# Moving the duplication of K from the gpsimd DMA queue to the sync queue, with neighbouring loop and wait rearrangements

A Trainium2 kernel in raw Bass, reviewed for correctness before it was run.

## The reference

~~~python
import math
import jax, jax.numpy as jnp
from jax import lax
import numpy as np
D_MODEL = 1024
BATCH = 1
SEQ = 1024
DEPTH = 1
CHUNK = 64
Q_BLOCK = 128
N_HEADS_ATTN = 8
HEAD_DIM = 64
V_HEAD_DIM = 2 * HEAD_DIM
QK_WIDTH = N_HEADS_ATTN * 2 * HEAD_DIM
ATTN_WIDTH = N_HEADS_ATTN * V_HEAD_DIM
POOL_WINDOWS = (2, 4, 8, 16)
N_POOL_GROUPS = len(POOL_WINDOWS)
POOL_WIDTH = D_MODEL
POOL_GROUP_WIDTH = POOL_WIDTH // N_POOL_GROUPS
N_BRANCHES = 2
IN_WIDTH = 2 * QK_WIDTH + ATTN_WIDTH + POOL_WIDTH + N_BRANCHES * D_MODEL
D_FF = 4 * D_MODEL
NUM_BUCKETS = 32
MAX_DISTANCE = 128
NORM_EPS = 1e-6
SUBLN_EPS = 1e-5
NEG_INF = -1e30
kernel_name = "chunk_causal_diffattn_pool_gated_hybrid"
def rms_norm(x, g, eps=NORM_EPS):
    xf = x.astype(jnp.float32)
    y = xf * lax.rsqrt(jnp.mean(xf * xf, axis=-1, keepdims=True) + eps)
    return (y * g.astype(jnp.float32)).astype(x.dtype)
def t5_bucket(rel):
    nb = NUM_BUCKETS // 2
    max_exact = nb // 2
    bucket = (rel > 0).astype(jnp.int32) * nb
    n = jnp.abs(rel)
    n_f = jnp.maximum(n, 1).astype(jnp.float32)
    large = max_exact + (jnp.log(n_f / max_exact) / math.log(MAX_DISTANCE / max_exact)
                         * (nb - max_exact)).astype(jnp.int32)
    large = jnp.minimum(large, nb - 1)
    return bucket + jnp.where(n < max_exact, n, large)
def diff_attention(q, k, v, rel_table, lam):
    B, S = q.shape[0], q.shape[1]
    n_blk = S // Q_BLOCK
    q_blocks = jnp.moveaxis(q.reshape(B, n_blk, Q_BLOCK, N_HEADS_ATTN, 2, HEAD_DIM), 1, 0)
    k_pos = jnp.arange(S, dtype=jnp.int32)
    scale = HEAD_DIM ** -0.5
    def block(args):
        qb, bi = args
        q_pos = bi * Q_BLOCK + jnp.arange(Q_BLOCK, dtype=jnp.int32)
        s = jnp.einsum('bqhcd,bkhcd->bchqk', qb, k).astype(jnp.float32) * scale
        bias = rel_table[t5_bucket(k_pos[None, :] - q_pos[:, None])]
        bias = jnp.moveaxis(bias, -1, 0).astype(jnp.float32)
        visible = (k_pos[None, :] // CHUNK) <= (q_pos[:, None] // CHUNK)
        s = jnp.where(visible, s + bias, NEG_INF)
        p = jax.nn.softmax(s, axis=-1)
        a = (p[:, 0] - lam * p[:, 1]).astype(v.dtype)
        return jnp.einsum('bhqk,bkhe->bqhe', a, v)
    o = lax.map(block, (q_blocks, jnp.arange(n_blk, dtype=jnp.int32)))
    return jnp.moveaxis(o, 0, 1).reshape(B, S, N_HEADS_ATTN, V_HEAD_DIM)
def causal_window_mean(u, w):
    S = u.shape[1]
    c = jnp.cumsum(u.astype(jnp.float32), axis=1)
    c_pad = jnp.pad(c, ((0, 0), (w, 0), (0, 0)))
    window_sum = c_pad[:, w:] - c_pad[:, :S]
    count = jnp.minimum(jnp.arange(S, dtype=jnp.int32) + 1, w).astype(jnp.float32)
    return (window_sum / count[None, :, None]).astype(u.dtype)
def multiscale_pool(u, w_grp, scale):
    B, S = u.shape[0], u.shape[1]
    ug = u.reshape(B, S, N_POOL_GROUPS, POOL_GROUP_WIDTH)
    z = jnp.stack([causal_window_mean(ug[:, :, g], w) - ug[:, :, g]
                   for g, w in enumerate(POOL_WINDOWS)], axis=2)
    z = jnp.einsum('bsgc,gcd->bsgd', z, w_grp).reshape(B, S, POOL_WIDTH)
    return z * scale
def setup_inputs(seed: int = 0) -> dict:
    key = jax.random.key(seed)
    ks = jax.random.split(key, 20)
    f32 = jnp.float32
    nrm = lambda k, shape, s: jax.random.normal(k, shape, f32) * s
    return {
        "x": nrm(ks[0], (BATCH, SEQ, D_MODEL), 1.0),
        "ln_mix_g": 1.0 + nrm(ks[1], (DEPTH, D_MODEL), 0.02),
        "w_in": nrm(ks[2], (DEPTH, D_MODEL, IN_WIDTH), D_MODEL ** -0.5),
        "rel_bias_table": nrm(ks[3], (NUM_BUCKETS, N_HEADS_ATTN), 0.5),
        "lambda_q1": nrm(ks[4], (DEPTH, HEAD_DIM), 0.1),
        "lambda_k1": nrm(ks[5], (DEPTH, HEAD_DIM), 0.1),
        "lambda_q2": nrm(ks[6], (DEPTH, HEAD_DIM), 0.1),
        "lambda_k2": nrm(ks[7], (DEPTH, HEAD_DIM), 0.1),
        "subln_g": 1.0 + nrm(ks[8], (DEPTH, V_HEAD_DIM), 0.02),
        "w_proj_attn": nrm(ks[9], (DEPTH, ATTN_WIDTH, D_MODEL), ATTN_WIDTH ** -0.5),
        "w_pool_grp": nrm(ks[10], (DEPTH, N_POOL_GROUPS, POOL_GROUP_WIDTH, POOL_GROUP_WIDTH), POOL_GROUP_WIDTH ** -0.5),
        "pool_scale": 1.0 + nrm(ks[11], (DEPTH, POOL_WIDTH), 0.02),
        "w_proj_pool": nrm(ks[12], (DEPTH, POOL_WIDTH, D_MODEL), POOL_WIDTH ** -0.5),
        "w_out": nrm(ks[13], (DEPTH, D_MODEL, D_MODEL), D_MODEL ** -0.5),
        "ln_mlp_g": 1.0 + nrm(ks[14], (DEPTH, D_MODEL), 0.02),
        "w_mlp_up": nrm(ks[15], (DEPTH, D_MODEL, D_FF), D_MODEL ** -0.5),
        "w_mlp_down": nrm(ks[16], (DEPTH, D_FF, D_MODEL), D_FF ** -0.5),
        "ln_final_g": 1.0 + nrm(ks[17], (D_MODEL,), 0.02),
    }
def reference(x, ln_mix_g, w_in, rel_bias_table, lambda_q1, lambda_k1, lambda_q2, lambda_k2,
              subln_g, w_proj_attn, w_pool_grp, pool_scale, w_proj_pool, w_out,
              ln_mlp_g, w_mlp_up, w_mlp_down, ln_final_g):
    B, S = x.shape[0], x.shape[1]
    splits = [QK_WIDTH, 2 * QK_WIDTH, 2 * QK_WIDTH + ATTN_WIDTH,
              2 * QK_WIDTH + ATTN_WIDTH + POOL_WIDTH]
    for l in range(DEPTH):
        h = rms_norm(x, ln_mix_g[l])
        proj = h @ w_in[l]
        q, k, v, u, gate_logits = jnp.split(proj, splits, axis=-1)
        q = q.reshape(B, S, N_HEADS_ATTN, 2, HEAD_DIM)
        k = k.reshape(B, S, N_HEADS_ATTN, 2, HEAD_DIM)
        v = v.reshape(B, S, N_HEADS_ATTN, V_HEAD_DIM)
        lambda_init = 0.8 - 0.6 * math.exp(-0.3 * l)
        lam = (jnp.exp(jnp.sum(lambda_q1[l].astype(jnp.float32) * lambda_k1[l].astype(jnp.float32)))
               - jnp.exp(jnp.sum(lambda_q2[l].astype(jnp.float32) * lambda_k2[l].astype(jnp.float32)))
               + lambda_init)
        o = diff_attention(q, k, v, rel_bias_table, lam)
        o = rms_norm(o, subln_g[l], SUBLN_EPS) * (1.0 - lambda_init)
        y_attn = o.reshape(B, S, ATTN_WIDTH) @ w_proj_attn[l]
        y_pool = multiscale_pool(u, w_pool_grp[l], pool_scale[l]) @ w_proj_pool[l]
        g_attn, g_pool = jnp.split(jax.nn.sigmoid(gate_logits), N_BRANCHES, axis=-1)
        x = x + (g_attn * y_attn + g_pool * y_pool) @ w_out[l]
        h = rms_norm(x, ln_mlp_g[l])
        x = x + jnp.square(jax.nn.relu(h @ w_mlp_up[l])) @ w_mlp_down[l]
    return rms_norm(x, ln_final_g)
_drawn_inputs = setup_inputs
def setup_inputs(seed=0):
    import zlib
    import numpy as np
    out = dict(_drawn_inputs(seed))
    spreads = {}
    factors = {'ln_mix_g': 2.938,
     'lambda_k1': 4.504,
     'lambda_q2': 4.8,
     'subln_g': 53.491,
     'pool_scale': 17.472,
     'ln_mlp_g': 10.74,
     'ln_final_g': 8.198}
    for name, (base, spread) in spreads.items():
        noise = np.random.default_rng([zlib.crc32(name.encode()), seed]).standard_normal(out[name].shape)
        drawn = base * np.exp(spread * noise) if base else spread * noise
        out[name] = __import__('jax').numpy.asarray(drawn.astype(out[name].dtype))
    for name, factor in factors.items():
        out[name] = (out[name] * factor).astype(out[name].dtype)
    return out
~~~

## The kernel before

This version passed the check below.

Parts that the change does not touch are left out, as marked.

~~~python
import math
from contextlib import ExitStack
import numpy as np
import concourse.bass as bass
from concourse import mybir
F32 = mybir.dt.float32
F32R = mybir.dt.float32r
ALU = mybir.AluOpType
ACT = mybir.ActivationFunctionType
AX = mybir.AxisListType
P = 128
D = 1024
S = 1024
HEADS = 8
HD = 64
KC = D // P
TB = S // P
HALF = S // 2
CHUNK = 64
WINDOWS = (2, 4, 8, 16)
PAD = WINDOWS[-1]
FF_GROUPS = 4
EPS = 1e-6
SUB_EPS = 1e-5
LAMBDA_INIT = 0.8 - 0.6 * math.exp(0.0)
NEG = -1e30
REL = 3 * P - 1
BUCKETS = 32
FAR = 15
Q0, K0, V0, U0, GA0, GP0 = 0, D, 2 * D, 3 * D, 4 * D, 5 * D
POOL_ORDER = [("u", 0), ("u", 1), ("u", 2), ("u", 3), ("grp", 0), ("grp", 1), ("u", 4), ("u", 5),
              ("grp", 2), ("grp", 3), ("u", 6), ("u", 7), ("grp", 4), ("grp", 5), ("grp", 6), ("grp", 7)]
N_GATED = len(POOL_ORDER)
N_HEAD = N_GATED + 2 * KC
N_GA = N_HEAD + 3 * HEADS
N_YA = N_GA + KC
N_OUT = N_YA + KC
N_MLP = N_OUT + KC
N_ALL = N_MLP + FF_GROUPS * 2 * KC
TILE_MM = 2 * KC * 3
HALF_MM = KC * 3
FILL = [(6, 6, 0), (6, 0, 6), (6, 0, 6), (12, 0, 6), (12, 0, 6), (6, 6, 6), (6, 6, 6), (6, 6, 6), (6, 6, 6)]
assert sum(map(sum, FILL)) == 3 * TILE_MM
ROUNDS = 2 + sum(1 if i < 4 else 2 for i in range(TB))
# ... lines 45 to 64 left out
def build(nc, x, ln_mix_g, w_in, rel_bias_table, lambda_q1, lambda_k1, lambda_q2, lambda_k2,
# ... lines 66 to 76 left out
    bias_rows = nc.dram_tensor("bias_rows", [HEADS, P, REL + 1], F32, kind="Internal")
    pool_part = nc.dram_tensor("pool_part", [KC, P, S], F32, kind="Internal").ap()
    attn_gate = nc.dram_tensor("attn_gate", [KC, P, S], F32, kind="Internal").ap()
    attn_out = nc.dram_tensor("attn_out", [HEADS, P, S], F32, kind="Internal").ap()
    with ExitStack() as ctx:
        def sb(name, shape, dt=F32, scope=ctx):
            return scope.enter_context(nc.sbuf_tensor(name, shape, dt))
        def sem(name):
            return ctx.enter_context(nc.semaphore(name))
# ... lines 86 to 147 left out
        lin_ps = ctx.enter_context(nc.psum_tensor("lin_ps", [P, 2, HALF], F32))
        s_ps = ctx.enter_context(nc.psum_tensor("s_ps", [P, 2, S], F32))
        t_ps = ctx.enter_context(nc.psum_tensor("t_ps", [P, HALF], F32))
        o_ps = ctx.enter_context(nc.psum_tensor("o_ps", [P, HALF], F32))
# ... lines 152 to 154 left out
        lin_full = sem("lin_full")
        lin_free = sem("lin_free")
        consts_in = sem("consts_in")
        table_in = sem("table_in")
# ... lines 159 to 184 left out
        qk_hi = sem("qk_hi")
        k_dup_in = [sem("k_dup_in0"), sem("k_dup_in1")]
        probs_zeroed = sem("probs_zeroed")
        scores_full = sem("scores_full")
# ... lines 189 to 218 left out
        resid_lo = sem("resid_lo")
        sq_summed = sem("sq_summed")
        ms_full = sem("ms_full")
        rms_std = sem("rms_std")
# ... lines 223 to 232 left out
        out_stored = [sem("out_stored0"), sem("out_stored1")]
        def load_w(sp, n, s, src, kc=KC, first=False):
            if not first:
                sp.wait_ge(w_lo_ready, n - 1)
            sp.dma_start(w_raw[:, s, 0:kc], src).then_inc(w_landed[s], 16)
        def split_hi(act, n, s, use, kc=KC, first=False):
            act.wait_ge(w_landed[s], 16 * use)
            if not first:
                act.wait_ge(lin_full, 2 * n - 2)
            act.activation(w_hi[:, s, 0:kc], w_raw[:, s, 0:kc], ACT.Copy).then_inc(w_hi_ready, 1)
        def split_lo(dve, n, s, kc=KC):
            dve.wait_ge(w_hi_ready, n + 1)
            dve.tensor_tensor(w_lo[:, s, 0:kc], w_raw[:, s, 0:kc], w_hi[:, s, 0:kc].bitcast(F32),
                              ALU.subtract).then_inc(w_lo_ready, 1)
        def lin_chunk(pe, n, s, rhs, a, b, kc=KC, first=False, wait_rhs=None):
            for m in range(a, b):
                half, r = divmod(m, 3 * kc)
                k, part = divmod(r, 3)
                if m == 0:
                    pe.wait_ge(w_lo_ready, n + 1)
                if r == 0 and not first:
                    pe.wait_ge(lin_free, 2 * n + half - 1)
                if part == 0 and wait_rhs is not None:
                    wait_rhs(half, k)
                w = w_lo if part == 0 else w_hi
                ins = pe.matmul(lin_ps[:, half], w[:, s, k], rhs(1 if part == 1 else 0, k, half),
                                start=r == 0, stop=r == 3 * kc - 1)
                if r == 3 * kc - 1:
                    ins.then_inc(lin_full, 1)
        def pool_buf(c):
            return (c // 2 + 1) % 2
        def scores_of(i):
            return s_ps[:, i % 2].rearrange("p (m n) -> p m n", m=2) if i < 4 else s_ps
        def flat(ap):
            return ap.rearrange("p a n -> p (a n)")
        def halfcols(half):
            return slice(half * HALF, (half + 1) * HALF)
        def act1_rhs(hl, k, half):
            return act1[:, hl, k, halfcols(half)]
        def act2_rhs(hl, k, half):
            return act2[:, hl, k, halfcols(half)]
        def pooled_rhs(hl, k, half):
            return pooled[:, hl, k, halfcols(half)]
        def pool_tile_src(kind, c):
            if kind == "u":
                return w_in_v[:, :, U0 + c * P:U0 + (c + 1) * P]
            return w_grp[c // 2][:, :, (c % 2) * P:(c % 2 + 1) * P]
        def pool_kc(n):
            return 2 if n < N_GATED and POOL_ORDER[n][0] == "grp" else KC
        def qkv_src(kind, h):
            return w_in_v[:, :, bass.ds((Q0, K0, V0)[kind] + h * P, P)]
        block = ctx.enter_context(nc.Block())
        @block.sync
        def _(sp):
            for t in range(4):
                sp.dma_start(xt[:, t], x_rows[t]).then_inc(x_in[t], 16)
            for n, (kind, c) in enumerate(POOL_ORDER):
                load_w(sp, n, n % 2, pool_tile_src(kind, c), pool_kc(n), first=n < 2)
            with sp.Fori(0, KC) as c:
                load_w(sp, N_GATED + 2 * c, 0, w_in_v[:, :, bass.ds(GP0 + c * P, P)])
                load_w(sp, N_GATED + 2 * c + 1, 1, w_pp[:, :, bass.ds(c * P, P)])
            for kind in range(3):
                load_w(sp, N_HEAD + kind, (N_HEAD + kind) % 2, qkv_src(kind, 0))
            def load_head(h, parity):
                for kind in range(3):
                    load_w(sp, N_HEAD + 3 * h + kind, (N_HEAD + parity + kind) % 2, qkv_src(kind, h))
            with sp.Fori(0, HEADS // 2 - 1) as j:
                load_head(2 * j + 1, 1)
                load_head(2 * j + 2, 0)
            load_head(HEADS - 1, 1)
            for n0, w in ((N_GA, None), (N_YA, w_pa), (N_OUT, w_o)):
                with sp.Fori(0, KC // 2) as j:
                    for b in range(2):
                        col = (2 * j + b) * P
                        src = w_in_v[:, :, bass.ds(GA0 + col, P)] if w is None else w[:, :, bass.ds(col, P)]
                        load_w(sp, n0 + 2 * j + b, b, src)
            def load_group(g):
                for f in range(KC):
                    load_w(sp, N_MLP + 16 * g + f, f % 2, w_up[:, :, bass.ds((g * KC + f) * P, P)])
                for c in range(KC):
                    load_w(sp, N_MLP + 16 * g + KC + c, c % 2,
                           w_down[:, bass.ds(g * KC, KC), c * P:(c + 1) * P])
            with sp.Fori(0, FF_GROUPS - 1) as g:
                load_group(g)
            load_group(FF_GROUPS - 1)
            for t in range(TB):
                sp.wait_ge(y_ready, t + 1)
                sp.dma_start(out_rows[t], o_rows[:, t % 2]).then_inc(out_stored[t % 2], 16)
            sp.wait_ge(out_stored[0], 16 * TB // 2)
            sp.wait_ge(out_stored[1], 16 * TB // 2)
        @block.gpsimd
        def _(pool):
            pool.memset(primer[:, 0:6], 0.0).then_inc(primer_set, 1)
            pool.wait_ge(primer_set, 1)
            for m, one_ahead in enumerate((*merged_out, *o_stored, *ga_stored)):
                pool.dma_start(primer[0:1, 8 + m:9 + m], primer[0:1, m:m + 1]).then_inc(one_ahead, 16)
            pool.wait_ge(bias_copied, 1)
            pool.dma_start(bias_rows.ap(), bias_sb.rearrange("h (a n) -> h a n", a=1).to_broadcast([HEADS, P, REL + 1])).then_inc(bias_stored, 16)
            def store_merged(c, b):
                pool.wait_ge(lin_free, 2 * (N_GATED + 2 * c) + 4)
                pool.dma_start(pool_part[bass.ds(c, 1)].rearrange("a p n -> p (a n)"), merged[:, b])\
                    .then_inc(merged_out[b], 16)
            with pool.Fori(0, KC // 2) as j:
                for b in range(2):
                    store_merged(2 * j + b, b)
            pool.wait_ge(bias_stored, 16)
            pool.wait_ge(merged_out[0], 16 * (1 + KC // 2))
            pool.wait_ge(merged_out[1], 16 * (1 + KC // 2))
            shifted = bass.AP(bias_rows, P - 1, [[REL, P], [P * (REL + 1), HEADS], [1, 2 * P]])
            pool.dma_start(near[:, :, :], shifted).then_inc(near_in, 16)
            def dup_k(h, n_k, b):
                pool.wait_ge(lin_free, 2 * n_k + 2)
                pool.dma_start(k_dup[HD:P, b, :, 0], k_dup[0:HD, b, :, 0]).then_inc(k_dup_in[b], 16)
                pool.dma_start(k_dup[0:HD, b, :, 1], k_dup[HD:P, b, :, 1]).then_inc(k_dup_in[b], 16)
            def store_o(h, p):
                pool.wait_ge(o_staged, 4 * h + p + 1)
                pool.dma_start(attn_out[bass.ds(h, 1), :, p * 2 * P:(p + 1) * 2 * P].rearrange("a p n -> p (a n)"),
                               o_stage[:, p % 2]).then_inc(o_stored[p % 2], 16)
            def head(h, b, fill):
                for p in range(4):
                    if fill and p == 3:
                        dup_k(h + 1, N_HEAD + 3 * (h + 1) + 1, 1 - b)
                    store_o(h, p)
            dup_k(0, N_HEAD + 1, 0)
            with pool.Fori(0, HEADS // 2 - 1) as j:
                head(2 * j, 0, True)
                head(2 * j + 1, 1, True)
            head(HEADS - 2, 0, True)
            head(HEADS - 1, 1, False)
            for b in range(2):
                pool.wait_ge(o_stored[b], 16 * (1 + 2 * HEADS))
            for b in range(2):
                pool.dma_start(o_raw[:, b], attn_out[b]).then_inc(o_in[b], 16)
            def store_gate(c, b):
                pool.wait_ge(ga_ready, 2 * c + 2)
                pool.dma_start(attn_gate[bass.ds(c, 1)].rearrange("a p n -> p (a n)"), ga_out[:, b])\
                    .then_inc(ga_stored[b], 16)
            with pool.Fori(0, HEADS // 2 - 1) as j:
                for b in range(2):
                    store_gate(2 * j + b, b)
                    pool.wait_ge(o_lo, 2 * j + b + 1)
                    pool.dma_start(o_raw[:, b], attn_out[bass.ds(2 * j + b + 2, 1)].rearrange("a p n -> p (a n)"))\
                        .then_inc(o_in[b], 16)
            for b in range(2):
                store_gate(HEADS - 2 + b, b)
            def load_merge(c, b):
                for m, src in enumerate((attn_gate, pool_part)):
                    pool.dma_start(ga_mp[:, b, m], src[bass.ds(c, 1)].rearrange("a p n -> p (a n)"))\
                        .then_inc(ga_mp_in[b], 16)
            for b in range(2):
                pool.wait_ge(ga_stored[b], 16 * (1 + KC // 2))
            for b in range(2):
                load_merge(b, b)
            with pool.Fori(0, KC // 2 - 1) as j:
                for b in range(2):
                    pool.wait_ge(merge_lo, 2 * (2 * j + b) + 2)
                    load_merge(2 * j + b + 2, b)
            pool.wait_ge(merge_lo, 2 * KC)
            def load_x(c, b):
                pool.dma_start(x_blk[:, b], x_cols[:, :, bass.ds(c * P, P)]).then_inc(x_blk_in[b], 16)
            for b in range(2):
                load_x(b, b)
            with pool.Fori(0, KC // 2 - 1) as j:
                for b in range(2):
                    pool.wait_ge(x_turned, 2 * j + b + 1)
                    load_x(2 * j + b + 2, b)
            pool.wait_ge(ms_full, 1)
            pool.dma_start(g_fin[:, :], ln_final_g.rearrange("(a n) -> a n", a=1).to_broadcast([P, D]))\
                .then_inc(g_fin_in, 16)
        @block.scalar
        def _(act):
            for t in range(4, TB):
                act.dma_start(xt[:, t], x_rows[t]).then_inc(x_in[t], 16)
            act.dma_start(ident[:, :], identity).then_inc(consts_in, 16)
            act.dma_start(g_mix[:, :], ln_mix_g[0].rearrange("(k p) -> p k", p=P),
                          allow_slow_non_contiguous=True).then_inc(consts_in, 16)
            act.dma_start(table[:, :], rel_bias_table).then_inc(table_in, 16)
            act.dma_start(select[:, :], bias_select).then_inc(table_in, 16)
            act.dma_start(g_mlp[:, :], ln_mlp_g[0].rearrange("(k p) -> p k", p=P),
                          allow_slow_non_contiguous=True).then_inc(consts_in, 16)
            act.dma_start(g_pool[:, :], pool_scale[0].rearrange("(k p) -> p k", p=P),
                          allow_slow_non_contiguous=True).then_inc(consts_in, 16)
            act.dma_start(g_sub[:, :], subln_g[0].rearrange("(p a) -> p a", a=1)).then_inc(consts_in, 16)
            act.dma_start(inv_cnt[:, :], inv_count.to_broadcast([P, PAD])).then_inc(consts_in, 16)
            for m, lam in enumerate((lambda_q1, lambda_k1, lambda_q2, lambda_k2)):
                act.dma_start(lam_in[:, m], lam.to_broadcast([P, HD])).then_inc(consts_in, 16)
            act.wait_ge(ones_set, 2)
            def square(t):
# ... lines 421 to 432 left out
            act.wait_ge(consts_in, 16 * 10)
            split_hi(act, 0, 0, 1, first=True)
            for g in range(KC):
                turn_hi(g)
            for t in range(4, TB):
                square(t)
            split_hi(act, 1, 1, 1, first=True)
            for g in range(KC, 2 * KC):
                turn_hi(g)
# ... lines 442 to 444 left out
            for n, (kind, c) in enumerate(POOL_ORDER):
# ... lines 446 to 457 left out
                split_hi(act, n + 2, n % 2, n // 2 + 2, pool_kc(n + 2))
            with act.Fori(0, KC) as c:
                for half in range(2):
                    act.wait_ge(lin_full, 2 * (N_GATED + 2 * c) + half + 1)
                    act.activation(gate[:, halfcols(half)], lin_ps[:, half], ACT.Exp, scale=-1.0)\
                        .then_inc(gate_exp, 1)
                split_hi(act, N_GATED + 2 * c + 2, 0, N_GATED // 2 + c + 2)
                split_hi(act, N_GATED + 2 * c + 3, 1, N_GATED // 2 + c + 2)
            def qkv_hi(h, b, kind, half):
                if kind == 2:
                    return
                act.wait_ge(lin_full, 2 * (N_HEAD + 3 * h + kind) + half + 1)
                c = halfcols(half)
                top, low = (q_st[0:HD, b, 0, c], q_st[HD:P, b, 1, c]) if kind == 0 else \
                    (k_dup[0:HD, b, 0, 0, c], k_dup[HD:P, b, 0, 1, c])
                scale = HD ** -0.5 if kind == 0 else 1.0
                act.activation(top, lin_ps[0:HD, half], ACT.Copy, scale=scale)
                act.activation(low, lin_ps[HD:P, half], ACT.Copy, scale=scale).then_inc(qk_hi, 1)
            def qkv_events(j, b, a, z):
                for e in range(a // HALF_MM + 1, z // HALF_MM + 1):
                    kind, half = divmod(e - 1, 2)
                    qkv_hi(2 * j + b, b, kind, half)
                    if half == 1:
                        split_hi(act, N_HEAD + 3 * (2 * j + b) + kind + 2, (b + kind) % 2,
                                 3 * j + (N_HEAD + 3 * b + kind) // 2 + 2)
            def attention(j, b, fill):
                h = 2 * j + b
                done = 0
                for i in range(TB + 1):
# ... lines 487 to 508 left out
                    if i < TB:
                        act.wait_ge(coef_ready, TB * h + i + 1)
                        act.activation(probs[:, par, 1, 0:keys], probs[:, par, 1, 0:keys], ACT.Copy,
                                       scale=coef[:, par, 2:3]).then_inc(scaled_ready, 1)
                    if fill:
                        qkv_events(j + b, 1 - b, done, done + before + between + after)
                        done += before + between + after
            for kind in range(3):
                for half in range(2):
                    qkv_hi(0, 0, kind, half)
                n = N_HEAD + kind
                split_hi(act, n + 2, n % 2, n // 2 + 2)
            with act.Fori(0, HEADS // 2 - 1) as j:
                attention(j, 0, True)
                attention(j, 1, True)
            attention(HEADS // 2 - 1, 0, True)
            attention(HEADS // 2 - 1, 1, False)
            with act.Fori(0, KC // 2) as j:
                for b in range(2):
                    c = 2 * j + b
                    n = N_GA + c
                    act.wait_ge(o_in[b], 16 * (j + 1))
                    act.activation(o_sq[:, b], o_raw[:, b], ACT.Square).then_inc(o_squared, 1)
                    for half in range(2):
                        act.wait_ge(lin_full, 2 * n + half + 1)
                        act.wait_ge(ga_stored[b], 16 * j + 16)
                        act.activation(ga_out[:, b, halfcols(half)], lin_ps[:, half], ACT.Exp, scale=-1.0)\
                            .then_inc(ga_exp, 1)
                    split_hi(act, n + 2, b, N_GA // 2 + j + 2)
                    act.wait_ge(o_sums, c + 1)
                    act.activation(o_std[:, b], s_ps[:, b], ACT.Sqrt, scale=1.0 / P, bias=eps_col[:, 1:2])\
                        .then_inc(o_std_ready, 1)
                    act.wait_ge(o_normed, c + 1)
                    act.activation(act2[:, 0, bass.ds(c, 1)].rearrange("p a n -> p (a n)"), o_raw[:, b], ACT.Copy,
                                   scale=g_sub[:, 0:1]).then_inc(o_hi, 1)
            with act.Fori(0, KC // 2) as j:
                for b in range(2):
                    c = 2 * j + b
                    for half in range(2):
                        act.wait_ge(merge_ready, 2 * c + half + 1)
                        act.activation(act1[:, 0, bass.ds(c, 1), halfcols(half)].rearrange("p a n -> p (a n)"),
                                       ga_mp[:, b, 0, halfcols(half)], ACT.Copy).then_inc(merge_hi, 1)
                    split_hi(act, N_YA + c + 2, b, N_YA // 2 + j + 2)
            with act.Fori(0, KC // 2) as j:
                for b in range(2):
                    c = 2 * j + b
                    n = N_OUT + c
                    act.wait_ge(x_turned, c + 1)
                    act.activation(resid[:, bass.ds(c, 1)].rearrange("p a n -> p (a n)"), s_ps[:, b], ACT.Copy)\
                        .then_inc(x_copied, 1)
                    act.wait_ge(lin_free, 2 * n + 2)
                    act.activation(act2[:, 0, bass.ds(c, 1)].rearrange("p a n -> p (a n)"),
                                   resid[:, bass.ds(c, 1)].rearrange("p a n -> p (a n)"), ACT.Copy,
                                   scale=g_now[:, b:b + 1]).then_inc(resid_hi, 1)
                    act.wait_ge(sq_summed, c + 1)
                    act.activation(sq[:, :], resid[:, bass.ds(c, 1)].rearrange("p a n -> p (a n)"), ACT.Square)\
                        .then_inc(resid_sq, 1)
                    split_hi(act, n + 2, b, N_OUT // 2 + j + 2)
            act.wait_ge(ms_full, 1)
            act.activation(rms_bc, s_ps[:, 0], ACT.Sqrt, scale=1.0 / D, bias=eps_col[:, 0:1]).then_inc(rms_std, 1)
            def mlp_group(g, last):
                for f in range(KC):
                    n = N_MLP + 16 * g + f
                    for half in range(2):
                        act.wait_ge(hid_ready, 2 * (KC * g + f) + half + 1)
                        act.activation(act1[:, 0, f, halfcols(half)], hid[:, half], ACT.Copy).then_inc(hid_hi, 1)
                    split_hi(act, n + 2, f % 2, N_MLP // 2 + 8 * g + f // 2 + 2)
                for c in range(KC):
                    n = N_MLP + 16 * g + KC + c
                    if not (last and c >= KC - 2):
                        split_hi(act, n + 2, c % 2, N_MLP // 2 + 8 * g + KC // 2 + c // 2 + 2)
            with act.Fori(0, FF_GROUPS - 1) as g:
                mlp_group(g, False)
            mlp_group(FF_GROUPS - 1, True)
            for t in range(TB):
                act.wait_ge(y_turned, t + 1)
                act.activation(final[:, :], s_ps[:, t % 2], ACT.Square, accum_out=ssq[:, t:t + 1]).then_inc(y_ssq, 1)
                act.wait_ge(y_ssq, t + 1)
                act.activation(std[:, t:t + 1], ssq[:, t:t + 1], ACT.Sqrt, scale=1.0 / D,
                               bias=eps_col[:, 0:1]).then_inc(y_std, 1)
        @block.vector
        def _(dve):
            steps = Steps(dve_steps)
            dve.memset(eps_col[:, 0:1], EPS).then_inc(ones_set, 1)
            dve.memset(eps_col[:, 1:2], SUB_EPS).then_inc(ones_set, 1)
            dve.memset(ones[:, :], 1.0).then_inc(ones_set, 1)
            for b in range(2):
                dve.memset(u_pad[:, b, 0:PAD], 0.0).then_inc(zeros_set, 1)
            for m, one_ahead in enumerate((exp_ready, t_lo)):
                dve.memset(primer[:, 6 + m:7 + m], 0.0).then_inc(one_ahead, 1)
            def scale_x(t):
                dve.wait_ge(x_std, t + 1)
                steps.signal(dve.reciprocal(std[:, t:t + 1], std[:, t:t + 1]))
                steps.wait(dve)
                dve.tensor_scalar(xt[:, t], xt[:, t], std[:, t:t + 1], None, ALU.mult).then_inc(x_scaled, 1)
            def turn_lo(g):
                dve.wait_ge(xt_hi, g + 1)
                k = g % KC
                c = halfcols(g // KC)
                dve.scalar_tensor_tensor(act1[:, 1, k, c], s_ps[:, (g // 2) % 2, halfcols(g % 2)], g_mix[:, k:k + 1],
# ... lines 609 to 619 left out
            dve.wait_ge(bias_mm, 1)
            dve.tensor_copy(bias_sb[:, :], t_ps[0:HEADS, 0:REL + 1]).then_inc(bias_copied, 1)
            dve.wait_ge(consts_in, 16 * 10)
            for m in range(2):
# ... lines 624 to 633 left out
            for n, (kind, c) in enumerate(POOL_ORDER):
                if kind == "u":
                    b = c % 2
                    w = WINDOWS[c // 2]
                    for half in range(2):
                        dve.wait_ge(lin_full, 2 * n + half + 1)
                        dve.tensor_copy(u_pad[:, b, PAD + half * HALF:PAD + (half + 1) * HALF], lin_ps[:, half])\
                            .then_inc(lin_free, 1)
                    dve.wait_ge(lin_free, 2 * n + 2)
                    src, reach = u_pad[:, b], 1
                    level = 0
# ... lines 645 to 665 left out
                else:
                    for half in range(2):
                        dve.wait_ge(pooled_hi, 2 * c + half + 1)
                        dve.scalar_tensor_tensor(pooled[:, 1, c, halfcols(half)], lin_ps[:, half], g_pool[:, c:c + 1],
                                                 pooled[:, 0, c, halfcols(half)].bitcast(F32),
                                                 ALU.mult, ALU.subtract).then_inc(lin_free, 1)
                split_lo(dve, n + 2, n % 2, pool_kc(n + 2))
            with dve.Fori(0, KC // 2) as j:
                steps.enter(j, 4)
                for b in range(2):
                    c = 2 * j + b
                    n = N_GATED + 2 * c
                    for half in range(2):
                        dve.wait_ge(gate_exp, 2 * c + half + 1)
                        dve.tensor_scalar(gate[:, halfcols(half)], gate[:, halfcols(half)], 1.0, None, ALU.add)\
                            .then_inc(lin_free, 1)
                        dve.wait_ge(lin_free, 2 * n + half + 1)
                        steps.signal(dve.reciprocal(gate[:, halfcols(half)], gate[:, halfcols(half)]))
                    split_lo(dve, n + 2, 0)
                    dve.wait_ge(merged_out[b], 16 * j + 16)
                    steps.wait(dve)
                    for half in range(2):
                        dve.wait_ge(lin_full, 2 * n + 2 + half + 1)
                        dve.tensor_tensor(merged[:, b, halfcols(half)], lin_ps[:, half], gate[:, halfcols(half)],
                                          ALU.mult).then_inc(lin_free, 1)
                    split_lo(dve, n + 3, 1)
            steps.leave(KC // 2)
            dve.wait_ge(lin_free, 2 * N_HEAD)
            for hl in range(2):
                dve.memset(probs_t[:, hl, 0, 0:P].bitcast(F32), 0.0).then_inc(probs_zeroed, 1)
            def qkv_lo(h, b, kind, half):
                c = halfcols(half)
                if kind == 2:
                    dve.wait_ge(lin_full, 2 * (N_HEAD + 3 * h + kind) + half + 1)
                    dve.tensor_copy(v_feat[:, c], lin_ps[:, half]).then_inc(lin_free, 1)
                    return
                dve.wait_ge(qk_hi, 4 * h + 2 * kind + half + 1)
                if kind == 0:
                    dve.scalar_tensor_tensor(q_st[HD:P, b, 0, c], lin_ps[0:HD, half], HD ** -0.5,
                                             q_st[0:HD, b, 0, c].bitcast(F32), ALU.mult, ALU.subtract)
                    dve.scalar_tensor_tensor(q_st[0:HD, b, 1, c], lin_ps[HD:P, half], HD ** -0.5,
                                             q_st[HD:P, b, 1, c].bitcast(F32), ALU.mult, ALU.subtract)\
                        .then_inc(lin_free, 1)
                else:
                    dve.tensor_tensor(k_dup[0:HD, b, 1, 0, c], lin_ps[0:HD, half],
                                      k_dup[0:HD, b, 0, 0, c].bitcast(F32), ALU.subtract)
                    dve.tensor_tensor(k_dup[HD:P, b, 1, 1, c], lin_ps[HD:P, half],
                                      k_dup[HD:P, b, 0, 1, c].bitcast(F32), ALU.subtract).then_inc(lin_free, 1)
            def qkv_events(j, b, a, z):
                for e in range(a // HALF_MM + 1, z // HALF_MM + 1):
                    kind, half = divmod(e - 1, 2)
                    qkv_lo(2 * j + b, b, kind, half)
                    if half == 1:
                        split_lo(dve, N_HEAD + 3 * (2 * j + b) + kind + 2, (b + kind) % 2)
            def attention(j, b, fill):
                h = 2 * j + b
                done = 0
# ... lines 723 to 783 left out
            with dve.Fori(0, KC // 2) as j:
                steps.enter(j, 2)
                for b in range(2):
                    c = 2 * j + b
                    n = N_GA + c
                    for half in range(2):
                        dve.wait_ge(ga_exp, 2 * c + half + 1)
                        dve.tensor_scalar(ga_out[:, b, halfcols(half)], ga_out[:, b, halfcols(half)], 1.0, None,
                                          ALU.add).then_inc(lin_free, 1)
                        dve.wait_ge(lin_free, 2 * n + half + 1)
                        dve.reciprocal(ga_out[:, b, halfcols(half)], ga_out[:, b, halfcols(half)])\
                            .then_inc(ga_ready, 1)
# ... lines 796 to 805 left out
            with dve.Fori(0, KC // 2) as j:
                for b in range(2):
# ... lines 808 to 810 left out
                    for half in range(2):
                        cols = halfcols(half)
                        dve.wait_ge(lin_full, 2 * n + half + 1)
                        dve.tensor_tensor(ga_mp[:, b, 0, cols], lin_ps[:, half], ga_mp[:, b, 0, cols], ALU.mult)\
                            .then_inc(lin_free, 1)
                        dve.wait_ge(lin_free, 2 * n + half + 1)
                        dve.tensor_tensor(ga_mp[:, b, 0, cols], ga_mp[:, b, 0, cols], ga_mp[:, b, 1, cols], ALU.add)\
                            .then_inc(merge_ready, 1)
# ... lines 819 to 822 left out
                    split_lo(dve, n + 2, b)
            dve.memset(sq_sum[:, :], 0.0).then_inc(sq_summed, 1)
            with dve.Fori(0, KC // 2) as j:
                steps.enter(j, 2)
                for b in range(2):
# ... lines 828 to 832 left out
                    for half in range(2):
                        part = flat(resid[:, bass.ds(c, 1), halfcols(half)])
                        dve.wait_ge(lin_full, 2 * n + half + 1)
                        dve.tensor_tensor(part, lin_ps[:, half], part, ALU.add).then_inc(lin_free, 1)
                    dve.wait_ge(lin_free, 2 * n + 2)
                    steps.wait(dve)
                    dve.wait_ge(resid_hi, c + 1)
# ... lines 840 to 842 left out
                    dve.wait_ge(resid_sq, c + 1)
                    dve.wait_ge(sq_summed, c + 1)
                    dve.tensor_tensor(sq_sum[:, :], sq_sum[:, :], sq[:, :], ALU.add).then_inc(sq_summed, 1)
                    split_lo(dve, n + 2, b)
            steps.leave(KC // 2)
# ... lines 848 to 850 left out
            def mlp_group(g, last):
                for f in range(KC):
                    n = N_MLP + 16 * g + f
                    for half in range(2):
                        cols = halfcols(half)
                        dve.wait_ge(lin_full, 2 * n + half + 1)
                        dve.tensor_tensor(hid[:, half], lin_ps[:, half], rms_bc[:, cols], ALU.mult)\
                            .then_inc(lin_free, 1)
                        dve.wait_ge(lin_free, 2 * n + half + 1)
                        dve.scalar_tensor_tensor(hid[:, half], hid[:, half], 0.0, hid[:, half], ALU.max, ALU.mult)\
                            .then_inc(hid_ready, 1)
# ... lines 862 to 866 left out
                for c in range(KC):
                    n = N_MLP + 16 * g + KC + c
                    for half in range(2):
                        dve.wait_ge(lin_full, 2 * n + half + 1)
                        part = resid[:, c, halfcols(half)]
                        dve.tensor_tensor(part, lin_ps[:, half], part, ALU.add).then_inc(lin_free, 1)
                    if not (last and c >= KC - 2):
                        split_lo(dve, n + 2, c % 2)
# ... lines 875 to 887 left out
        def _(pe):
            pe.wait_ge(table_in, 32)
            pe.matmul(t_ps[0:HEADS, 0:REL + 1], table[:, :], select[:, :], start=True, stop=True).then_inc(bias_mm, 1)
            pe.wait_ge(consts_in, 16 * 10)
            def turn_x(g):
# ... lines 893 to 953 left out
            def values(h, p):
# ... lines 955 to 962 left out
                ins.then_inc(o_full, 1)
            def attention(j, b, fill):
                h = 2 * j + b
                done = 0
                for i in range(TB + 1):
                    if i < TB:
                        if i == 0:
                            pe.wait_ge(lin_free, 2 * (N_HEAD + 3 * h) + 4)
                            pe.wait_ge(k_dup_in[b], 32 * (j + 1))
                        scores(h, b, i)
                    before, between, after = FILL[i] if fill else (0, 0, 0)
# ... lines 974 to 976 left out
                    for r in range(rounds):
# ... lines 978 to 980 left out
                        if i == 0:
                            if r == 0:
                                pe.wait_ge(lin_free, 2 * (N_HEAD + 3 * h) + 6)
                            turn_v(h, r)
                        else:
# ... lines 986 to 999 left out
            with pe.Fori(0, KC // 2) as j:
                for b in range(2):
# ... lines 1002 to 1007 left out
                    ins.then_inc(o_sums, 1)
            pe.wait_ge(o_lo, HEADS)
            with pe.Fori(0, KC // 2) as j:
                for b in range(2):
                    lin_chunk(pe, N_YA + 2 * j + b, b, act2_rhs, 0, TILE_MM)
            pe.wait_ge(merge_lo, 2 * KC)
            with pe.Fori(0, KC // 2) as j:
                for b in range(2):
# ... lines 1016 to 1020 left out
                    lin_chunk(pe, N_OUT + c, b, act1_rhs, 0, TILE_MM)
            pe.wait_ge(sq_summed, KC + 1)
            for half in range(2):
                ins = pe.matmul(s_ps[:, 0, halfcols(half)], ones[:, :], sq_sum[:, halfcols(half)],
# ... lines 1025 to 1037 left out
            for t in range(TB):
                if t >= 2:
                    pe.wait_ge(y_ready, t - 1)
                if t == 0:
                    pe.wait_ge(lin_free, 2 * N_ALL)
                for k in range(KC):
                    ins = pe.transpose(s_ps[:, t % 2, k * P:(k + 1) * P], resid[:, k, t * P:(t + 1) * P], ident[:, :])
                ins.then_inc(y_turned, 1)
_INS = ["x", "ln_mix_g", "w_in", "rel_bias_table", "lambda_q1", "lambda_k1", "lambda_q2", "lambda_k2",
# ... lines 1047 to 1060 left out
def kernel(**inputs):
# ... lines 1062 to 1065 left out
    for name, a in [(k, np.ascontiguousarray(inputs[k])) for k in _INS] + list(shape_constants().items()):
        arrays[f"in_{name}"] = a
        args.append(nc.dram_tensor(f"in_{name}", a.shape, mybir.dt.from_np(a.dtype), kind="ExternalInput").ap())
    out = nc.dram_tensor("out_0", (1, S, D), F32, kind="ExternalOutput").ap()
# ... lines 1070 to 1073 left out
~~~

## The change

The copies that put each K component on both partition halves now go out from the sync engine beside the weight loads, as plain F32 byte copies. The gpsimd queue is left with a simple store loop over the heads. The loads of the gated pool phase run two chunks per loop trip. The scalar engine takes its `sq_summed` wait ahead of the residual's high-part write, so that the square follows without another wait.

~~~diff
--- before.py
+++ after.py
@@ -287,20 +287,30 @@
             for t in range(4):
                 sp.dma_start(xt[:, t], x_rows[t]).then_inc(x_in[t], 16)
             for n, (kind, c) in enumerate(POOL_ORDER):
                 load_w(sp, n, n % 2, pool_tile_src(kind, c), pool_kc(n), first=n < 2)
-            with sp.Fori(0, KC) as c:
-                load_w(sp, N_GATED + 2 * c, 0, w_in_v[:, :, bass.ds(GP0 + c * P, P)])
-                load_w(sp, N_GATED + 2 * c + 1, 1, w_pp[:, :, bass.ds(c * P, P)])
+            with sp.Fori(0, KC // 2) as j:
+                for b in range(2):
+                    c = 2 * j + b
+                    load_w(sp, N_GATED + 2 * c, 0, w_in_v[:, :, bass.ds(GP0 + c * P, P)])
+                    load_w(sp, N_GATED + 2 * c + 1, 1, w_pp[:, :, bass.ds((c + 1) * P - P, P)])
             for kind in range(3):
                 load_w(sp, N_HEAD + kind, (N_HEAD + kind) % 2, qkv_src(kind, 0))
             def load_head(h, parity):
                 for kind in range(3):
                     load_w(sp, N_HEAD + 3 * h + kind, (N_HEAD + parity + kind) % 2, qkv_src(kind, h))
+            def dup_k(h, b):
+                sp.wait_ge(lin_free, 2 * (N_HEAD + 3 * h + 1) + 2)
+                sp.dma_start(k_dup[HD:P, b, :, 0].bitcast(F32), k_dup[0:HD, b, :, 0].bitcast(F32)).then_inc(k_dup_in[b], 16)
+                sp.dma_start(k_dup[0:HD, b, :, 1].bitcast(F32), k_dup[HD:P, b, :, 1].bitcast(F32)).then_inc(k_dup_in[b], 16)
             with sp.Fori(0, HEADS // 2 - 1) as j:
                 load_head(2 * j + 1, 1)
+                dup_k(2 * j, 0)
                 load_head(2 * j + 2, 0)
+                dup_k(2 * j + 1, 1)
             load_head(HEADS - 1, 1)
+            dup_k(HEADS - 2, 0)
+            dup_k(HEADS - 1, 1)
             for n0, w in ((N_GA, None), (N_YA, w_pa), (N_OUT, w_o)):
                 with sp.Fori(0, KC // 2) as j:
                     for b in range(2):
                         col = (2 * j + b) * P
@@ -339,27 +349,15 @@
             pool.wait_ge(merged_out[0], 16 * (1 + KC // 2))
             pool.wait_ge(merged_out[1], 16 * (1 + KC // 2))
             shifted = bass.AP(bias_rows, P - 1, [[REL, P], [P * (REL + 1), HEADS], [1, 2 * P]])
             pool.dma_start(near[:, :, :], shifted).then_inc(near_in, 16)
-            def dup_k(h, n_k, b):
-                pool.wait_ge(lin_free, 2 * n_k + 2)
-                pool.dma_start(k_dup[HD:P, b, :, 0], k_dup[0:HD, b, :, 0]).then_inc(k_dup_in[b], 16)
-                pool.dma_start(k_dup[0:HD, b, :, 1], k_dup[HD:P, b, :, 1]).then_inc(k_dup_in[b], 16)
             def store_o(h, p):
                 pool.wait_ge(o_staged, 4 * h + p + 1)
                 pool.dma_start(attn_out[bass.ds(h, 1), :, p * 2 * P:(p + 1) * 2 * P].rearrange("a p n -> p (a n)"),
                                o_stage[:, p % 2]).then_inc(o_stored[p % 2], 16)
-            def head(h, b, fill):
+            with pool.Fori(0, HEADS) as h:
                 for p in range(4):
-                    if fill and p == 3:
-                        dup_k(h + 1, N_HEAD + 3 * (h + 1) + 1, 1 - b)
                     store_o(h, p)
-            dup_k(0, N_HEAD + 1, 0)
-            with pool.Fori(0, HEADS // 2 - 1) as j:
-                head(2 * j, 0, True)
-                head(2 * j + 1, 1, True)
-            head(HEADS - 2, 0, True)
-            head(HEADS - 1, 1, False)
             for b in range(2):
                 pool.wait_ge(o_stored[b], 16 * (1 + 2 * HEADS))
             for b in range(2):
                 pool.dma_start(o_raw[:, b], attn_out[b]).then_inc(o_in[b], 16)
@@ -555,13 +553,13 @@
                     n = N_OUT + c
                     act.wait_ge(x_turned, c + 1)
                     act.activation(resid[:, bass.ds(c, 1)].rearrange("p a n -> p (a n)"), s_ps[:, b], ACT.Copy)\
                         .then_inc(x_copied, 1)
+                    act.wait_ge(sq_summed, c + 1)
                     act.wait_ge(lin_free, 2 * n + 2)
                     act.activation(act2[:, 0, bass.ds(c, 1)].rearrange("p a n -> p (a n)"),
                                    resid[:, bass.ds(c, 1)].rearrange("p a n -> p (a n)"), ACT.Copy,
                                    scale=g_now[:, b:b + 1]).then_inc(resid_hi, 1)
-                    act.wait_ge(sq_summed, c + 1)
                     act.activation(sq[:, :], resid[:, bass.ds(c, 1)].rearrange("p a n -> p (a n)"), ACT.Square)\
                         .then_inc(resid_sq, 1)
                     split_hi(act, n + 2, b, N_OUT // 2 + j + 2)
             act.wait_ge(ms_full, 1)
~~~

## The check

The check is the build for the chip, then a run in the instruction-level simulator with its race detector on. The run must end, and the outputs must be finite and agree with the reference within bounds. The ways it can end:

A. it passes
B. a data race: two accesses to the same memory (SBUF, PSUM or DRAM) that nothing orders, a PSUM bank conflict among them
C. a semaphore race: a wait that different increments can meet, or an increment or clear that is not ordered with a wait and can change what the wait sees
D. deadlock or hang: instructions wait on each other for ever, whether the build finds the cycle, the simulator stops, or the run times out
E. NaN or inf turns up in an output or on the way
F. wrong values: finite, but they differ from the reference by more than the check allows
G. a read of memory that was never written or still holds another tile's data, or an access out of bounds
H. the build refuses the kernel: no space, an operand or instruction that the hardware rules do not allow, or a check of the builder such as low-precision accumulation
I. the chip stops the program with an error

## The review, before the run

**Order on the sync queue (highest risk).** `load_w` for chunk n waits for `w_lo_ready >= n - 1`.
- The last load of `load_head(2j+1)` is chunk N_HEAD+6j+5. It waits until chunk N_HEAD+6j+3 has been split.
- DVE issues that split after `qkv_lo` of chunk N_HEAD+6j+1, which is K of head 2j. The following `dup_k(2j, 0)` needs `lin_free >= 2*(N_HEAD+6j+1)+2`, so its wait is already met.
- The same arithmetic holds for `dup_k(2j+1, 1)` after `load_head(2j+2)`, and for `dup_k(6, 0)` after `load_head(7)`.
- `dup_k(7, 1)` is the only one that can really block, and the N_GA loads sit behind it. It needs DVE to free K of head 7, chunk N_HEAD+22, whose weights are already queued.
- The scalar engine raises `qk_hi` for that half before its `split_hi` of N_GA. DVE does `qkv_lo` before its `split_lo` of N_GA. No cycle is visible.
- This assumes that hidden DVE work ahead of that event does not need scalar work of the next attention step.

**`k_dup` contents.** The sources are written by the scalar engine (hi) and DVE (lo). DVE waits for `qk_hi` and increments `lin_free` after its second write. The new wait, `2 * (N_HEAD + 3 * h + 1) + 2`, equals the old `2 * n_k + 2`. The two copies touch disjoint quarters.

**`k_dup` reuse.** Head h+2 reuses parity b. K of head h+2 is computed in PE's `attention` of head h+1, after every score of head h. The chain copy → `k_dup_in` → PE → `lin_full` → scalar and DVE writes covers both overwrites.

**`k_dup_in` counts.** There are two copies of 16 per head and four heads per parity. PE waits for `32 * (j + 1)`, the full total. The next pair on that semaphore starts only after PE has passed this wait. Heads 0–5 are covered in the loop and 6 and 7 after it, each once.

**DMA dtype.** By the Trainium skill's DMA page, a float32r destination always counts as a cast, which only gpsimd queues may do. The `.bitcast(F32)` on both sides makes the copy plain. The values were already rounded, so the bits are the same. A build rule that a float32r matmul operand must be written as float32r could object. The unchanged `probs_t[...].bitcast(F32)` memset, which passed, speaks against a strict form of it.

**Gpsimd loop.** `Fori(0, HEADS)` with four `store_o` calls waits for `4*h+p+1` and gives 16 stores per parity. With the primer this is `16 * (1 + 2 * HEADS)`, as waited for. Loading `o_raw` afterwards stays ordered behind the copies through PE and `o_staged`.

**Lost transitive order (least trusted).** The old first copy followed gpsimd's waits for `bias_stored` and `merged_out`, so `k_dup_in` carried those orders to PE. Now it does not. This matters only if an attention buffer shares bytes with `merged` or `bias_sb`, and the allocation is hidden.
- Scalar and DVE together already write every `k_dup[b=0]` byte range on half the partitions without waiting for the last merged stores. `merged` spans all partitions, so it cannot lie under `k_dup[b=0]`, or the old version would have raced.
- Later attention writes should follow `near_in`, since `near` is loaded after those waits. Where `near_in` is waited for is not shown.

**Gated loads.** Four trips of two keep chunk order and slots. `(c + 1) * P - P` is `c * P`, at most 896, so the slice ends at 1024.

**`sq_summed` move.** For block c the scalar engine needs the memset plus c earlier sums. DVE finishes those before its adds for block c raise `lin_free` to 2n+2, which the next line waits for anyway. No cycle, no lost order.

**Numerics and bounds.** No arithmetic, shape or PSUM use changes. The copies are [64, 2, 1024] with 4 KiB runs.

Chances: A 0.68, B 0.10, C 0.02, D 0.05, E 0.01, F 0.02, G 0.01, H 0.10, I 0.01.

Forecast: A

## The result

The version passed the check.

## An earlier try

An earlier version of this change was refused by the build:

~~~text
ValueError: only gpsimd can initiate dmas that cast (dtypes that differ, or float32r to float32r), but attempted to cast in_=AP(tensor=SBTensorHandle(name='k_dup', shape=VecI64([128, 2, 2, 2, 1024]), dtype=dt.float32r, base_partition=0, manual_sbuf_range=None, manual_base_name=None, donated_from=None), offset=0, ap=[[8192, 64], [2048, 2], [1, 1024]], const_val=None, runtime_checks=(), dep_tracking_offset=None) to out=AP(tensor=SBTensorHandle(name='k_dup', shape=VecI64([128, 2, 2, 2, 1024]), dtype=dt.float32r, base_partition=0, manual_sbuf_range=None, manual_base_name=None, donated_from=None), offset=524288, ap=[[8192, 64], [2048, 2], [1, 1024]], const_val=None, runtime_checks=(), dep_tracking_offset=None)
  line 1067, in kernel: build(nc, *args, out)
  line 285, in build: @block.sync
  line 306, in _: dup_k(2 * j, 0)
  line 302, in dup_k: sp.dma_start(k_dup[HD:P, b, :, 0], k_dup[0:HD, b, :, 0]).then_inc(k_dup_in[b], 16)
~~~

From that version to this one:

~~~diff
--- before.py
+++ after.py
@@ -282,31 +282,32 @@
         def qkv_src(kind, h):
             return w_in_v[:, :, bass.ds((Q0, K0, V0)[kind] + h * P, P)]
         block = ctx.enter_context(nc.Block())
         @block.sync
         def _(sp):
             for t in range(4):
                 sp.dma_start(xt[:, t], x_rows[t]).then_inc(x_in[t], 16)
             for n, (kind, c) in enumerate(POOL_ORDER):
                 load_w(sp, n, n % 2, pool_tile_src(kind, c), pool_kc(n), first=n < 2)
-            with sp.Fori(0, KC) as c:
-                col = sp.snap(c * P)
-                load_w(sp, N_GATED + 2 * c, 0, w_in_v[:, :, bass.ds(GP0 + col, P)])
-                load_w(sp, N_GATED + 2 * c + 1, 1, w_pp[:, :, bass.ds(col, P)])
+            with sp.Fori(0, KC // 2) as j:
+                for b in range(2):
+                    c = 2 * j + b
+                    load_w(sp, N_GATED + 2 * c, 0, w_in_v[:, :, bass.ds(GP0 + c * P, P)])
+                    load_w(sp, N_GATED + 2 * c + 1, 1, w_pp[:, :, bass.ds((c + 1) * P - P, P)])
             for kind in range(3):
                 load_w(sp, N_HEAD + kind, (N_HEAD + kind) % 2, qkv_src(kind, 0))
             def load_head(h, parity):
                 for kind in range(3):
                     load_w(sp, N_HEAD + 3 * h + kind, (N_HEAD + parity + kind) % 2, qkv_src(kind, h))
             def dup_k(h, b):
                 sp.wait_ge(lin_free, 2 * (N_HEAD + 3 * h + 1) + 2)
-                sp.dma_start(k_dup[HD:P, b, :, 0], k_dup[0:HD, b, :, 0]).then_inc(k_dup_in[b], 16)
-                sp.dma_start(k_dup[0:HD, b, :, 1], k_dup[HD:P, b, :, 1]).then_inc(k_dup_in[b], 16)
+                sp.dma_start(k_dup[HD:P, b, :, 0].bitcast(F32), k_dup[0:HD, b, :, 0].bitcast(F32)).then_inc(k_dup_in[b], 16)
+                sp.dma_start(k_dup[0:HD, b, :, 1].bitcast(F32), k_dup[HD:P, b, :, 1].bitcast(F32)).then_inc(k_dup_in[b], 16)
             with sp.Fori(0, HEADS // 2 - 1) as j:
                 load_head(2 * j + 1, 1)
                 dup_k(2 * j, 0)
                 load_head(2 * j + 2, 0)
                 dup_k(2 * j + 1, 1)
             load_head(HEADS - 1, 1)
             dup_k(HEADS - 2, 0)
             dup_k(HEADS - 1, 1)
             for n0, w in ((N_GA, None), (N_YA, w_pa), (N_OUT, w_o)):
~~~

## Which parts matter

Each of these was run through the same check:

- the change without its part at lines 299 to 303 (from `with sp.Fori(0, HEADS // 2 - 1) as j:`) of the kernel before: deadlocked ("DeadlockException: Deadlock detected! / simulate(): machine quiescent with 9 timeline(s) still parked — deadlock: /   core 0 I-9106: parked on SemWait { wait: SyncWait { sync_type: semaphore, id: 103, ant_name: Some("w_lo_ready"), wait_mode: sem_ge_reg, wait_value: None, wait_reg: Some("SP_tmp_194") }, receive_overhead_ns: 0 }")
- the change without its part at lines 343 to 346 (from `def dup_k(h, n_k, b):`) of the kernel before: passed the check
- the change without its part at lines 559 to 559 (from `act.wait_ge(lin_free, 2 * n + 2)`) of the kernel before: passed the check

## Why

**Plain copies on the sync queue.** The earlier try decides this. It issued `sp.dma_start(k_dup[HD:P, b, :, 0], k_dup[0:HD, b, :, 0])` with `float32r` on both sides, and the build refused it: "only gpsimd can initiate dmas that cast (dtypes that differ, or float32r to float32r)". The present version adds `.bitcast(F32)` to source and destination, so the copy moves bytes and the build accepts it. The pass also shows that the builder does not object to matmul operands filled through an F32 view here. The earlier try also differed in the gated load loop (`sp.snap`). The build stopped later, in `dup_k`, so whether that try's loop was sound is not run.

**Place of the copies among the loads.** The last load of `load_head(2 * j + 1, 1)` is chunk N_HEAD+6j+5. By `sp.wait_ge(w_lo_ready, n - 1)` it waits until chunk N_HEAD+6j+3 is split. In the code shown, that split follows `qkv_lo` of K of head 2j, so `dup_k(2 * j, 0)` then finds its `lin_free` count met.

One place later would be too late. In `attention`, PE meets `pe.wait_ge(k_dup_in[b], 32 * (j + 1))` before the fill work for the next head. `load_head(2 * j + 2, 0)` contains chunk N_HEAD+6j+7, which needs chunk N_HEAD+6j+5 split. That split comes after Q of head 2j+1, which is fill work. With the copy behind that load, sync would wait for PE's fill while PE, earlier in its own code, waited for the copy. That exact order is not run.

The run without lines 299 to 303 is close to it. No engine issues the copies, PE's wait can never be met, and the run ends in a deadlock with a timeline parked on `w_lo_ready` through an SP register. So nothing else raises `k_dup_in` far enough, and the code shown has no other source.

**The last copy.** N_HEAD is 32, so K of head 7 is chunk 54 and `dup_k(HEADS - 1, 1)` waits for `lin_free >= 110`. Its weights were loaded by `load_head(HEADS - 1, 1)`. Chunk 56, the first N_GA load, sits behind this copy. The scalar engine issues `qkv_hi` before its `split_hi` of chunk 56, and DVE issues `qkv_lo` before its `split_lo`. The wait for 110 is therefore met without chunk 56.

**Counts and reuse.** Each head adds 32 to one `k_dup_in`, and PE waits for the full total. K of head h+2 is computed after PE's scores of head h, so neither the writes nor the copies can overtake those readers.

**The moved wait.** The run without the part at line 559 leaves out the inserted `act.wait_ge(sq_summed, c + 1)`. Read as that insertion alone, with the later line still deleted, the scalar loop has no `sq_summed` wait at all, and it passes. `act.wait_ge(lin_free, 2 * n + 2)` carries the order, because DVE issues its earlier sums before the adds that raise `lin_free`.

**What is not settled.** The run without lines 343 to 346 only keeps a definition in the gpsimd block that nothing calls, so its pass says nothing about ordering. The old copies on gpsimd also came after its waits on `bias_stored` and `merged_out`. The race detector finds no race with that order gone, but the line that replaces it, if one is needed, lies in parts left out.

## On a chip

By the Trainium skill's page "DMA: Bandwidth & Descriptors", only the full completion count shows that a copy has landed, and PE waits for the full 32 per head. The pairs of scalar and DVE writes that feed the copy carry an increment only on the second instruction; that the first has also landed by then on a chip is not shown for the scalar engine. For DVE, the Trainium skill's page "VectorE: DVE Perf Modes" gives a model in which an instruction whose operands start in another 32-partition quadrant than the one before starts only when the earlier ones have finished, and the K pair (partitions 0 and 64) fits it. This was already so before the change.

## The review in hindsight

The review forecast a pass and was right. The deciding step was the chunk count: the last load of `load_head(2j+1)` waits for a split that DVE issues after K of head 2j, so the copy's "wait is already met". Its reading of the bitcast, "makes the copy plain", is what the refused earlier try and this pass together confirm.

Its statement that `lin_free` already covers the moved `sq_summed` wait is borne out by the run that leaves the insertion out.

One thing was missing. It showed that the chosen place works but not how narrow it is. PE's `k_dup_in` wait stands before the fill, so the copy of head 2j, if put behind `load_head(2 * j + 2, 0)`, would by the printed code close a cycle. The lines for that were printed, except PE's fill code itself. The lost order through `bias_stored` and `merged_out`, its least trusted place, showed no race.

## What to carry to other kernels

When a DMA moves to another engine's queue, check first that this queue may issue it: a float32r to float32r copy was refused off gpsimd, and an F32 view on both sides made it legal. Then find the waits ahead of it in the new queue and ask whether any of them needs work that comes after the wait for this DMA. Count who still raises its semaphore: with the old issue removed and the new one left out, the kernel deadlocked. A wait whose removal still passes may be redundant because another wait carries the order; the pass alone does not show which, so find that other wait in the code before moving either.
